# A change to a kernel

A Trainium2 kernel in raw Bass. Each change is traced through the code before it is run; then its result is given, and at the end why.

## The inputs

From the reference program:

~~~python
D_MODEL = 1024
BATCH = 1
SEQ = 512
DEPTH = 2
D_FF = 4 * D_MODEL
NORM_EPS = 1e-6
N_EVEN = (DEPTH + 1) // 2
N_ODD = DEPTH // 2
GDN_HEADS = 8
GDN_HEAD_DIM = 64
GDN_WIDTH = GDN_HEADS * GDN_HEAD_DIM
GDN_CONV = 4
GDN_CHUNK = 64
SC_WIDTH = D_MODEL - GDN_WIDTH
SC_CONV = 3
EVEN_IN = 4 * GDN_WIDTH + 2 * GDN_HEADS + 3 * SC_WIDTH
NSA_HEADS = 16
NSA_HEAD_DIM = D_MODEL // NSA_HEADS
NSA_KV_GROUPS = 4
NSA_HPG = NSA_HEADS // NSA_KV_GROUPS
NSA_KV_WIDTH = NSA_KV_GROUPS * NSA_HEAD_DIM
CMP_BLOCK = 32
CMP_STRIDE = 16
CMP_HIDDEN = 256
SEL_BLOCK = 64
N_SELECT = 16
WINDOW = 512
Q_BLOCK = 128
ODD_IN = NSA_HEADS * NSA_HEAD_DIM + 6 * NSA_KV_WIDTH + 3 * NSA_HEADS
ROPE_THETA = 500000.0
ROPE_DIM = NSA_HEAD_DIM // 4
N_HEADS = D_MODEL // 128
QK_NOPE_DIM = 64
QK_ROPE_DIM = 32
QK_HEAD_DIM = QK_NOPE_DIM + QK_ROPE_DIM
V_HEAD_DIM = 64
ATTN_WIDTH = N_HEADS * V_HEAD_DIM
Q_LORA_RANK = D_MODEL // 4
KV_LORA_RANK = D_MODEL // 4
ROPE_THETA_2 = 10000.0
N_BRANCHES = 2
def setup_inputs(seed=0):
    out = dict(first_inputs(seed))
    for name, value in second_inputs(seed + 1).items():
        if name != "x":
            out[name + "_2"] = value
    return out
def setup_inputs(seed=0):
    import zlib
    import numpy as np
    out = dict(_drawn_inputs(seed))
    spreads = {}
    factors = {'mix_norm': 4.146,
     'mlp_norm': 5.125,
     'final_norm': 5.281,
     'ev_o_norm': 8.0,
     'od_cmp_pos': 3.553,
     'norm_g_2': 4.035,
     'q_latent_g_2': 8.0,
     'kv_latent_g_2': 8.0,
     'w_uq_2': 3.502,
     'q_head_g_2': 8.0,
     'k_head_g_2': 8.0,
     'b_merge_2': 7.545}
    for name, (base, spread) in spreads.items():
        noise = np.random.default_rng([zlib.crc32(name.encode()), seed]).standard_normal(out[name].shape)
        drawn = base * np.exp(spread * noise) if base else spread * noise
        out[name] = jnp.asarray(drawn.astype(out[name].dtype))
    for name, factor in factors.items():
        out[name] = (out[name] * factor).astype(out[name].dtype)
    return out
~~~

## The kernel

This version passes the check below. Parts that the changes do not touch are left out, as marked.

~~~python
import numpy as np
from concourse import mybir
F32 = mybir.dt.float32
F32R = mybir.dt.float32r
BF16 = mybir.dt.bfloat16
ACT = mybir.ActivationFunctionType
ALU = mybir.AluOpType
AX = mybir.AxisListType.X
P = 128
T = 512
D = 1024
KT = D // P
NT = T // P
FF_PARTS = 4
RING = 3
TILES = 8
# ... lines 17 to 20 left out
N_CMP = T // 16
# ... lines 22 to 25 left out
FK = T // 2 // P
# ... lines 27 to 36 left out
NSA_STEPS = [(0, (0, 1)), (1, (0, 1)), (2, (0,)), (2, (1,)), (3, (0,)), (3, (1,))]
NSA_ITEMS = [(j, qt, brs) for j in range(8) for qt, brs in NSA_STEPS]
NSA_LAST = len(NSA_STEPS) - 1
def columns(widths):
    at, out = 0, {}
# ... lines 42 to 50 left out
PARAMS, PARAMS_N = columns([
# ... lines 52 to 57 left out
AB_ROWS = 40
def rope_rows(theta, rot, base, width):
    f4 = np.float32
    half = rot // 2
    inv = (f4(theta) ** (-np.arange(half, dtype=f4) / f4(half))).astype(f4)
    ang = np.arange(T, dtype=f4)[None, :] * inv[:, None]
    cos, sin, part = np.ones((P, T), f4), np.zeros((P, T), f4), np.zeros((P, P), f4)
# ... lines 65 to 73 left out
def constant_arrays():
# ... lines 75 to 84 left out
    cos, sin, _ = rope_rows(10000.0, MLA_ROPE, 0, MLA_ROPE)
    sin = np.where(np.arange(P)[:, None] % MLA_ROPE < MLA_ROPE // 2, -sin, sin)
    ang = 2 * np.pi * (np.arange(P)[:, None] * np.arange(P)[None, :] % P) / P
    norm = 1.0 / np.sqrt(T * P)
# ... lines 89 to 92 left out
def stream_of(inp):
# ... lines 94 to 96 left out
    def add(tiles):
        tiles = list(tiles)
        assert len(tiles) % TILES == 0
        for n in range(0, len(tiles), TILES):
            blocks.append(np.concatenate(tiles[n:n + TILES], 1))
    def out_major(w):
# ... lines 103 to 112 stand in the diff
    ab[:, 0:GDN_H], ab[:, 32:32 + GDN_H] = w[:, 2048:2056], w[:, 2056:2064]
    blocks.append(pad(np.concatenate([ab[k:k + P] for k in range(0, D, P)], 1), TILES * P))
    for first in (512, 0, 1024, 1536):
        add(out_major(w[:, first:first + 512]))
    for m in range(4):
        for first in (2064 + 512, 2064 + 1024, 2064):
# ... lines 119 to 133 left out
    for key, half in NSA_FRONT:
# ... lines 135 to 152 left out
        for part in (ckv, cq, kpe, uf):
# ... lines 154 to 162 left out
        add(b for k in range(FK) for part in (dft_even, dft_odd) for b in in_major(part[k * P:(k + 1) * P]))
        pa, pf = out_major(inp["w_attn_proj_2"][l]), out_major(inp["w_fourier_proj_2"][l])
# ... lines 165 to 172 left out
    def put(name, a, n=0):
        at = PARAMS[name][0] + n
        out[:a.shape[0], at:at + a.shape[1]] = a
# ... lines 176 to 197 left out
        gain = inp["q_head_g_2"][l]
# ... lines 199 to 201 left out
        gain = inp["k_head_g_2"][l]
# ... lines 203 to 208 left out
GDN_TILES = [("qkv", i) for i in QKV_ORDER] + [("z", i) for i in range(4)]\
# ... lines 210 to 224 left out
ROOTS_AT = {4: (4, 1), 6: (6, 3), 14: (0, 5), 17: (2, 7)}
# ... lines 226 to 234 left out
    if key[0] in ("kk1", "kk2", "qk"):
        return [(key[0], 2 * key[1] + s) for s in range(2)]
    if key[0] in ("y5", "d5"):
# ... lines 238 to 243 left out
        NSA_FRONT += [(("q", 3 + 4 * kv + 2 * m), 0)] if 2 * kv + m < 3 else []
NSA_FRONT = [((("ks", 0), half) if key == ("q", 8) else (key, half)) for key, half in NSA_FRONT]
# ... lines 246 to 251 stand in the diff
    def use(key, pool):
        b = pool * GEMM_BANKS + turn[pool] % 4
        turn[pool] += 1
        take(key, b, key in early or pool == 1 and key[0] not in ("lat", "hs2", "kpe"))
    def take(key, b, announced=True):
        bank[key] = (b, uses[b], fills[b])
        uses[b] += 1
        fills[b] += announced
    def take_pair(key, b):
        take(key, b)
        beside[key] = uses[b + 1]
    def gemm(keys, blocks, pool=0, apart=False):
        nonlocal at
        if apart:
            early.update(keys[:-1])
        for key in keys:
# ... lines 268 to 273 stand in the diff
        for key in keys:
            split[key] = len(split)
    def norm(n):
        scratch("ssq", n)
        if n != "final":
            splits(*[("h", n, k) for k in range(KT)])
    def each(name, *rest, n):
# ... lines 281 to 291 stand in the diff
        gemm([tile], 1)
        for k in range(KT):
# ... lines 294 to 321 left out
    for key, half in NSA_FRONT:
# ... lines 323 to 339 left out
        for key in keys:
# ... lines 341 to 349 left out
    for l in range(LAYERS2):
# ... lines 351 to 355 left out
        for which in (1, 0):
# ... lines 357 to 380 left out
        for m in range(KT):
            each("ga", l, m, n=1)
            each("gf", l, m, n=1)
# ... lines 384 to 390 stand in the diff
    at = (nc.sbuf_base + 63) // 64 * 64
    top = nc.sbuf_usable_end
    def put(name, shape, offset, dtype=F32):
        size = (4 * int(np.prod(shape[1:])) + 31) // 32 * 32
        assert offset + size <= top, (name, offset + size - top)
        return nc.alloc_sbuf_tensor_at(name, shape, dtype, offset=offset), offset + size
    c.x, at = put("x", [P, KT, T], at)
    c.raw, at = put("raw", [P, RING, TILES * P], at)
    c.w_hi, at = put("w_hi", [P, RING, TILES * P], at, F32R)
    c.w_lo, at = put("w_lo", [P, RING, TILES * P], at, F32R)
    c.stage, at = put("stage", [P, 3, T], at)
    c.common, at = put("common", [P, COMMON_N], at)
    c.params, at = put("params", [P, PARAMS_N], at)
    c.tiny, at = put("tiny", [P, 64], at)
    c.norm_r, _ = put("norm_r", [P, 2, T], at, F32R)
    c.norm, at = put("norm", [P, 2, T], at)
    at_rstd = at
    c.XT, _ = put("XT", [P, 2, T], at)
    c.rope_x, _ = put("rope_x", [P, 3, T], at)
    c.rstd, at = put("rstd", [P, 2, T], at)
    c.sq, at = put("sq", [P, 2, T], at)
    at = (at + 63) // 64 * 64
    phase = at
    at += 4 * max(PHASE_N, PHASE0_N + 2 * T)
    at = (at + 63) // 64 * 64
    c.phase0, _ = put("phase0", [P, PHASE0_N], phase)
    c.eg, _ = put("eg", [P, 2, T], phase + 4 * PHASE0_N)
    c.phase1, _ = put("phase1", [P, PHASE1_N], phase)
    c.phase2, _ = put("phase2", [P, PHASE2_N], phase)
    tail = (top - 2 * 32768) // 64 * 64
    h, a, local = tail, tail + 32768, at
    c.h_hi, _ = put("h_hi", [P, KT, T], h, F32R)
    c.h_lo, _ = put("h_lo", [P, KT, T], h + 16384, F32R)
    c.a_hi, _ = put("a_hi", [P, KT, T], a, F32R)
# ... lines 425 to 431 stand in the diff
    c.z, o = put("z", [P, 4, T], o)
    c.Ld, _ = put("Ld", [P, GDN_H * NT, BASE], o)
    c.MT, o = put("MT", [P, 2, T], o)
    c.Ls, _ = put("Ls", [P, BASE, BASE], o)
    c.kbe, o = put("kbe", [P, NT, P], o)
    c.vtok, o = put("vtok", [P, NT, P], o)
    c.outer, _ = put("outer", [P, BASE * BASE // 4], o)
    c.Y5, o = put("Y5", [P, 8 * 32], o)
    c.Y6, o = put("Y6", [P, 8 * 64], o)
    c.inv, _ = put("inv", [P, BASE, BASE], o)
    c.invT, _ = put("invT", [P, BASE, BASE], o + 4096)
# ... lines 443 to 446 left out
    c.gc_row, _ = put("gc_row", [P, T], o)
# ... lines 448 to 451 left out
    c.S, o = put("S", [P, 4, P], h)
# ... lines 453 to 456 left out
    c.AT0, _ = put("AT0", [P, 4, T], a)
    c.AT1, _ = put("AT1", [P, 4, T], a + 16384)
# ... lines 459 to 485 left out
    c.v2, _ = put("v2", [P, NT, T], local)
    c.z_a, _ = put("z_a", [P, 4, T], o)
    c.z_f, _ = put("z_f", [P, 4, T], o + 8192)
    c.cn_hi, o = put("cn_hi", [P, 4, T], o, F32R)
    c.cn_lo, o = put("cn_lo", [P, 4, T], o, F32R)
    c.d_hi, _ = put("d_hi", [P, FK, FG, 2 * P], o, F32R)
    c.d_lo, _ = put("d_lo", [P, FK, FG, 2 * P], o + 8192, F32R)
    c.m_hi, _ = put("m_hi", [P, KT, T], o, F32R)
    c.m_lo, _ = put("m_lo", [P, KT, T], o + 16384, F32R)
    c.q2_r, _ = put("q2_r", [P, MLA_H, T], o, F32R)
    c.q2, o = put("q2", [P, MLA_H, T], o)
    c.k2_r, _ = put("k2_r", [P, 4, T], o, F32R)
    c.k2, o = put("k2", [P, 4, T], o)
    c.k2_pe_r, _ = put("k2_pe_r", [P, 2, T], o, F32R)
    c.k2_pe, o = put("k2_pe", [P, 2, T], o)
    c.k_hi, _ = put("k_hi", [P, 4, T], a, F32R)
    c.q_hi, _ = put("q_hi", [P, 4, T], a + 16384, F32R)
    odd = [put("u_odd_0", [P, 2, T // 2], o)[0]]
    c.q_root, _ = put("q_root", [P, NT, MLA_H], o + 2048)
    o += 4096
    c.head_t, _ = put("head_t", [P, 2, T], a + 16384)
# ... lines 507 to 514 left out
    c.sig, _ = put("sig", [P, 4, T], local)
    c.probT2, _ = put("probT2", [P, 2, 2, T], a + 8192)
    c.kpe, _ = put("kpe", [P, T], a + 8192 + 4096)
    c.k_root, _ = put("k_root", [P, 4, T], a)
    c.kn = [far[:, 0, :], far[:, 1, :], c.probT2[:, 0, 0, :], c.probT2[:, 0, 1, :]]
    assert o <= tail, o - tail
    c.u_f, _ = put("u_f", [P, 4, T], a + 16384 + 8192)
def add_semaphores(nc, ctx, c):
    def sem(name):
        return ctx.enter_context(nc.semaphore(name))
    c.raw_loaded = [sem(f"raw_loaded_{i}") for i in range(RING)]
    c.bank_filled = [sem(f"bank_filled_{i}") for i in range(8)]
    c.bank_read = [sem(f"bank_read_{i}") for i in range(8)]
# ... lines 528 to 533 left out
    c.phase2_loaded = sem("phase2_loaded")
    c.out_written = sem("out_written")
# ... lines 536 to 546 stand in the diff
    c.norm_sum = sem("norm_sum")
    c.norm_ready = sem("norm_ready")
# ... lines 549 to 607 left out
def program_tensor(pe, nc, c, block, bank, split, beside, early):
    mm = nc.tensor.matmul
    ident, ones = c.common[:, 0:P], c.common[:, P:2 * P]
    sums = [0]
    def claim(key):
        b, n, _ = bank[key]
# ... lines 614 to 617 left out
        b, n, _ = bank[key]
# ... lines 619 to 625 left out
    def read(key):
        b, n, _ = bank[key]
        pe.wait_ge(c.bank_read[b], n + 1)
    def three(out, w_hi, w_lo, x_hi, x_lo, first, last):
        mm(out, w_hi, x_lo, start=first, stop=False)
        mm(out, w_lo, x_hi, start=False, stop=False)
        return mm(out, w_hi, x_hi, start=False, stop=last)
    def gemm(key, x_hi, x_lo, tile0=0, needs=None, cols=T, view=None, beside=None, width=P):
        out = claim(key)[0:width, 0:cols]
        if view:
            out = view(out)
        for k in range(len(x_hi)):
            b, t = block[key][0] + (tile0 + k) // TILES, (tile0 + k) % TILES
            if k == 0 or t == 0:
                pe.wait_ge(c.w_lo_ready, b + 1)
            if needs:
                needs(k)
            w = slice(t * width, t * width + width)
            ins = three(out, c.w_hi[:, b % RING, w], c.w_lo[:, b % RING, w], x_hi[k], x_lo[k],
                        k == 0, k == len(x_hi) - 1)
            if t == TILES - 1:
                ins.then_inc(c.block_used, 1)
            elif key in early and k == len(x_hi) - 1:
                ins.then_inc(fill(key), 1)
            if beside:
                beside(k)
    def token_major(keys, x_hi, x_lo, n_in, needs=None, beside=None):
        outs = [claim(key) for key in keys]
        first, last = block[keys[0]]
        for k in range(n_in):
            b, half = first + k // 2, k % 2
# ... lines 657 to 669 left out
    def sum_squares(key, over, n=1, rows=P):
        out = claim(key)
        for k in range(n):
            i = sums[0]
            pe.wait_ge(c.sq_ready, i + 1)
            mm(out[0:rows, :], over, c.sq[0:rows, i % 2, :], start=k == 0, stop=k == n - 1).then_inc(c.sq_used, 1)
            sums[0] += 1
    def norm_sum(n):
# ... lines 678 to 680 left out
        mm(out[:, :], ones, c.norm[:, i % 2, :], start=True, stop=True).then_inc(fill(("ssq", n)), 1)
    def tiles(t, n=KT, first=0):
        return [t[:, first + k, :] for k in range(n)]
    def parted(*key, first=0):
# ... lines 685 to 697 stand in the diff
    k0 = {n: c.phase0[:, a:a + w] for n, (a, w) in PHASE0.items()}
    chunks = [slice(ch * P, ch * P + P) for ch in range(NT)]
    pair = [slice(64 * s, 64 * s + 64) for s in range(2)]
    low, high = pair
# ... lines 702 to 817 left out
        gemm(tile, h_hi, h_lo, beside=beside_tile(t))
# ... lines 819 to 896 left out
    for key, half in NSA_FRONT:
# ... lines 898 to 904 left out
        ins = mm(out[:, tt:tt + 1], c.norm[0:1, NORMS.index(2) % 2, tt * P:tt * P + P], ones[0:1, 0:1], start=True, stop=True)
# ... lines 906 to 909 left out
        ins = nc.tensor.transpose(out[:, 48 * tt:48 * tt + 48], c.gate_row[0:48, tt * P:tt * P + P], ident[0:48, 0:48])
    ins.then_inc(fill(("gateT",)), 1)
    pa = {n: c.params[:, a:a + w] for n, (a, w) in PARAMS.items()}
# ... lines 913 to 916 left out
        ins = mm(out[:, 0:P], pa["cmp_k_w2"][:, k * P:k * P + P], c.hid_k[:, k, :], start=k == 0, stop=k == 1)
# ... lines 918 to 1010 left out
    for l in range(LAYERS2):
# ... lines 1012 to 1122 left out
        for k in range(FK):
            for g in range(FG):
# ... lines 1125 to 1128 left out
                if k == 0:
                    ins = mm(out[0:1, P:2 * P], c.u_f[:, g, T // 2:T // 2 + 1], k2["dft_d"][:, 0:P], start=False, stop=True,
                             skip_group_check=True)
                ins.then_inc(fill(key), 1)
        outs = [claim(("f", l, g)) for g in range(FG)]
        first = block[("f", l, 0)][0]
        for k in range(FK):
            pe.wait_ge(c.w_lo_ready, first + k + 1)
            slot, last = (first + k) % RING, k == FK - 1
# ... lines 1138 to 1154 left out
def x_final(eng, c, bank, n, k):
    if n == 0:
        eng.wait_ge(c.x_loaded[k // 2], 16)
        return
    if n == 4:
        eng.wait_ge(c.final_ready, k + 1)
        return
    key = {1: ("out", 0, k), 2: ("down", 0, FF_PARTS - 1, k), 3: ("out", 1, k), "final": ("down", 1, FF_PARTS - 1, k),
           5: ("out2", 0, k)}[n]
    b, use, _ = bank[key]
    eng.wait_ge(c.bank_read[b], use + 1)
def norm_gain(c, pa, n, k):
    if n == "final":
        return c.tiny[:, 24 + k:25 + k]
    name, first = {0: ("mix_norm", 0), 1: ("mlp_norm", 0), 2: ("mix_norm", KT), 3: ("mlp_norm", KT), 5: ("norm2", KT)}[n]
    return pa[name][:, first + k:first + k + 1]
def by_phase(row):
    return row.rearrange("p (h c) -> p h c", h=8)
def block_positions(pa):
# ... lines 1174 to 1180 stand in the diff
    eps = pa["eps"]
    count = {"w": 0, "sq": 0, "used": 0, "rstd": 0, "step": 0, "norm_sq": 0}
    reader = [None, None]
    def weights(upto):
        while count["w"] <= min(upto, n_blocks - 1):
            b = count["w"]
            act.wait_ge(c.raw_loaded[b % RING], 16 * (b // RING + 1))
# ... lines 1188 to 1193 stand in the diff
        weights(block[key][1] + 2)
        if key in early:
            return filled(key)
        act.wait_ge(c.block_used, block[key][1] + 1)
        return c.psum[bank[key][0]]
    def filled(key):
        b, _, n = bank[key]
        act.wait_ge(c.bank_filled[b], n + 1)
        return c.psum[b]
    def read(key):
        b, n, _ = bank[key]
        act.wait_ge(c.bank_read[b], n + 1)
    def release(key):
        return c.bank_read[bank[key][0]]
    def step(ins):
        ins.then_inc(c.scalar_step, 1)
        count["step"] += 1
        act.wait_ge(c.scalar_step, count["step"])
# ... lines 1212 to 1216 left out
    def square(src, rows=P):
# ... lines 1218 to 1220 left out
    def log_mean(dst, key, width, n=1, rows=P):
# ... lines 1222 to 1226 left out
        for key, out in zip(keys, outs):
            log_mean(out, key, width, n)
        for key, out in zip(keys, outs):
# ... lines 1230 to 1232 left out
    def hi(key, dst, after=None):
        if after:
            read(after)
        elif key in source:
            act.wait_ge(c.split_src, source[key] + 1)
        f(dst, c.stage[:, split[key] % 3, :], ACT.Copy).then_inc(c.split_hi, 1)
    def norm_square(n, k):
        slot = NORMS.index(n) % 2
        if k == 0:
            dst = c.norm[:, slot, :]
        else:
            i = count["norm_sq"]
            dst = square_buffer(i, c.norm_sum, i + 1)
            count["norm_sq"] += 1
        f(dst, c.x[:, k, :], ACT.Square).then_inc(c.norm_sq, 1)
    def norm_hi(n, k):
        f(c.h_hi[:, k, :], c.x[:, k, :], ACT.Copy, scale=norm_gain(c, pa, n, k)).then_inc(c.split_hi, 1)
# ... lines 1250 to 1254 left out
    def norm_root(n):
        out = c.norm[:, NORMS.index(n) % 2, :]
        f(out, filled(("ssq", n))[:, :], ACT.Ln, bias=eps, scale=1.0 / D).then_inc(release(("ssq", n)), 1)
        read(("ssq", n))
        f(out, out, ACT.Exp, scale=-0.5).then_inc(c.norm_ready, 1)
    def products_before_norm(n, *key):
        for m in range(KT):
            passed(*key, m)
# ... lines 1263 to 1281 stand in the diff
            else:
                products_before_norm((2, "final")[layer], "down", layer, q)
# ... lines 1284 to 1365 left out
        last = GDN_TILES[t - 1] if t else ("",)
# ... lines 1367 to 1419 left out
    def step_hi(ch):
        key, cols = ("ya", ch), slice(ch * P, ch * P + P)
        read(("o", ch))
        f(c.a_hi[:, 0:4, cols], c.stage[:, split[key] % 3, :].rearrange("p (a i) -> p a i", a=4), ACT.Copy).then_inc(c.split_hi, 1)
    def step_root(ch):
        log_mean(c.on_r[:, :], ("on", ch), GDN_D)
        read(("on", ch))
        f(c.on_r[:, :], c.on_r[:, :], ACT.Exp, scale=-0.5).then_inc(c.on_root, 1)
# ... lines 1428 to 1434 left out
    for m in range(NT, KT):
        passed("outb", m)
        if m == NT + 1:
# ... lines 1438 to 1444 stand in the diff
    read(("gl_gates",))
    f(c.gate_row[0:48, :], c.gate_row[0:48, :], ACT.Sigmoid).then_inc(c.gate_ready, 1)
    act.wait_ge(c.kc_pad, 2)
    for kv in range(2):
        f(by_phase(c.kc_hi[:, kv, 4, :])[:, :, 0:2], block_positions(pa), ACT.Copy).then_inc(c.kc_hi_ready, 1)
# ... lines 1450 to 1461 left out
    def gather(i):
        key, rows = rope_tiles[i]
# ... lines 1464 to 1470 left out
    for kv in range(2):
        for m in range(2):
# ... lines 1473 to 1475 left out
            dst, src = c.hid_k[:, m, :], out[:, 0:P]
            if kv:
                dst = c.hid_v[:, m, :].rearrange("p (g n c) -> p g n c", g=4, n=4)
                src = src.rearrange("p (g c) -> p g c", g=4).unsqueeze(2).to_broadcast([P, 4, 4, N_CMP])
# ... lines 1480 to 1483 left out
    key = ("kcb",)
    act.wait_ge(c.kcb_clear, 1)
    for s in range(2):
        rows = slice(64 * s, 64 * s + 64)
        src = filled(key)[rows, 0:P].rearrange("p (n s c) -> p n s c", s=2, c=N_CMP)[:, :, s]
        ins = f(c.kcb[rows, :, s, :], src, ACT.Copy)
# ... lines 1490 to 1496 left out
        key = ("pcT", qt)
        f(c.pcT[:, :, qt * P:(qt + 1) * P], filled(key)[:, :].rearrange("p (i q) -> p i q", i=4), ACT.Copy)\
            .then_inc(release(key), 1)
    first = block[("v", 0)][0]
# ... lines 1501 to 1527 left out
    for i in range(len(NSA_ITEMS) + 3):
        if 2 <= i < len(NSA_ITEMS) + 2:
            key, (_, qt, brs) = ("t1", i - 2), NSA_ITEMS[i - 2]
            n, end = i - 2, len(brs) * (qt + 1) * P
# ... lines 1532 to 1544 left out
        if i >= 4 and (i - 4) % len(NSA_STEPS) == NSA_LAST:
            j = (i - 4) // len(NSA_STEPS)
            act.wait_ge(c.attn_out, j + 1)
            f(c.a_hi[:, j, :], c.psum[bank[("o1", j)][0]][:, :], ACT.Copy).then_inc(c.attn_hi, 1)
# ... lines 1549 to 1555 stand in the diff
        first = block[("ckv", l, 0)][1]
        weights(first + 2)
# ... lines 1558 to 1622 left out
        key, q_root = ("hs2", l, "q"), c.q_root[:, :, :].rearrange("p n h -> p (n h)")
# ... lines 1624 to 1627 left out
        f(q_root, q_root, ACT.Exp, scale=-0.5).then_inc(c.q_root_ready, 1)
# ... lines 1629 to 1675 left out
        for m in range(KT):
            for branch, name in enumerate(("ga", "gf")):
# ... lines 1678 to 1680 left out
                f(gate, gate, ACT.Sigmoid, bias=pa["merge"][:, at:at + 1]).then_inc(c.sig_ready, 1)
# ... lines 1682 to 1685 left out
        if l < LAYERS2 - 1:
            products_before_norm(5 + l, "out2", l)
# ... lines 1688 to 1694 stand in the diff
    pa = {n: c.params[:, a:a + w] for n, (a, w) in PARAMS.items()}
    ident = c.common[:, 0:P]
    count = {"step": 0, "rstd": 0, "norm_sq": 0, "norm_sum": 0}
    def product(key):
        if key in early:
            return filled(key)
        dve.wait_ge(c.block_used, block[key][1] + 1)
        return c.psum[bank[key][0]]
    def filled(key):
        b, _, n = bank[key]
        dve.wait_ge(c.bank_filled[b], n + 1)
        return c.psum[b]
    def read(key):
        b, n, _ = bank[key]
        dve.wait_ge(c.bank_read[b], n + 1)
    def release(key):
        return c.bank_read[bank[key][0]]
    def step(ins):
        ins.then_inc(c.vector_step, 1)
        count["step"] += 1
        dve.wait_ge(c.vector_step, count["step"])
    def rstd(rows=P):
# ... lines 1717 to 1719 left out
    def stage(key, writes=True):
# ... lines 1721 to 1723 left out
    def lo(key, hi, dst):
        dve.wait_ge(c.split_hi, split[key] + 1)
        tt_op(dst, stage(key, False), hi.bitcast(F32), ALU.subtract).then_inc(c.split_lo, 1)
# ... lines 1727 to 1731 left out
    def norm_add(n, k):
        count["norm_sq"] += 1
        if k > 1:
            add_square(NORMS.index(n) % 2)
    def add_square(slot):
# ... lines 1737 to 1740 left out
        tt_op(c.norm[:, slot, :], c.norm[:, slot, :], c.sq[:, i % 2, :], ALU.add).then_inc(c.norm_sum, 1)
# ... lines 1742 to 1746 left out
    def sums_before_norm(n, *key):
        for m in range(KT):
            add_to_x((*key, m), m)
            if m:
                norm_lo(n, m - 1)
                norm_add(n, m)
        norm_lo(n, KT - 1)
        norm_add(n, KT)
# ... lines 1755 to 1772 stand in the diff
    v.memset(c.X[:, :, :], 0.0).then_inc(c.x_clear, 1)
    dve.wait_ge(c.params_loaded, 16)
# ... lines 1775 to 1781 left out
    key = ("ab",)
    tt_op(x_row, product(key)[ab, :], r[ab, :], ALU.mult).then_inc(release(key), 1)
# ... lines 1784 to 1950 left out
    def step_lo(ch):
        key, cols = ("ya", ch), slice(ch * P, ch * P + P)
# ... lines 1953 to 1983 left out
    add_to_x(("outb", NT + 1), NT + 1)
# ... lines 1985 to 1991 stand in the diff
    v.memset(c.kcb[:, :, :, :], 0.0).then_inc(c.kcb_clear, 1)
    r = root(2)
    key = ("gl_gates",)
    tt_op(c.gate_row[0:48, :], product(key)[0:48, :], r[0:48, :], ALU.mult).then_inc(release(key), 1)
    dve.wait_ge(c.kc_pad, 2)
    for n in range(5):
        if n < 4:
            kv, i = n // 2, n % 2
            bank_key = (("kc", "vc")[kv], i)
            tt_op(stage(("kc", kv, i)), product(bank_key)[:, :], r, ALU.mult).then_inc(release(bank_key), 1)
        if n:
# ... lines 2003 to 2009 left out
            for g in range(2):
                for s in range(2):
                    rows = slice(64 * s, 64 * s + 64)
                    hi_part, lo_part = [by_phase(t[rows, kv, 2 * i + g, :])[:, :, 0:N_CMP].rearrange("p h c -> p c h")
# ... lines 2014 to 2017 left out
    for key, half in NSA_FRONT:
        if key[0] == "q":
            stt(c.q[:, key[1], :], product(key)[:, :], NSA_D ** -0.5, r, ALU.mult, ALU.mult).then_inc(release(key), 1)
        if half:
            i, n = 2 * key[1] + key[2], 5 * N_CMP
            out, low = product(key), c.rope_t[:, i, 0:n]
# ... lines 2024 to 2086 left out
    for i in range(len(NSA_ITEMS) + 2):
        if i < len(NSA_ITEMS):
            key, (_, qt, brs) = ("s1", i), NSA_ITEMS[i]
            n, end = len(brs), (qt + 1) * P
# ... lines 2091 to 2094 left out
        if 1 <= i <= len(NSA_ITEMS):
# ... lines 2096 to 2098 left out
            w, end = 2 * len(brs), (qt + 1) * P
# ... lines 2100 to 2104 left out
                    v.tensor_scalar(e, e, c.nb[:, n % 4, m:m + 1], c.gate[:, qt, g:g + 1], ALU.mult, ALU.mult)\
                        .then_inc(c.prob_ready, 1)
# ... lines 2107 to 2113 stand in the diff
    r = root("final")
    for k in range(KT):
        stt(c.x[:, k, :], c.x[:, k, :], pa["final_norm"][:, k:k + 1], r, ALU.mult, ALU.mult).then_inc(c.final_ready, 1)
# ... lines 2117 to 2119 left out
    for l in range(LAYERS2):
# ... lines 2121 to 2123 left out
        for i in LATENTS:
            key = (("cq", "ckv")[i // 2], l, i % 2)
            tt_op(c.c[:, i, :], product(key)[:, :], r, ALU.mult).then_inc(release(key), 1)
# ... lines 2127 to 2132 left out
        t0, t1 = c.head_t[pe_rows, 0, :], c.head_t[pe_rows, 1, :]
# ... lines 2134 to 2256 left out
        for m in range(KT + 1):
            if m < KT:
# ... lines 2259 to 2268 left out
                tt_op(stage(("m", l, m)), g[0], g[1], ALU.add).then_inc(c.split_src, 1)
# ... lines 2270 to 2276 left out
def rope_keys_hi(c, l):
    return [c.k_pe_hi[:, :], c.norm_r[:, 1 - NORMS.index(4 + l) % 2, :]]
def squares_before(l):
# ... lines 2280 to 2286 stand in the diff
        c = Core()
        c.in_common, c.in_phase0, c.in_phase1, c.in_phase2, c.in_params = in_common, in_phase0, in_phase1, in_phase2, in_params
# ... lines 2289 to 2292 left out
        c.row_dram = nc.dram_tensor("row_dram", [2 * GDN_H, T], F32)[:, :]
# ... lines 2294 to 2297 left out
        def _(sp):
            for i in range(KT // 2):
                if i == 1:
                    sp.dma_start(c.raw[:, 0, 0:TILES * AB_ROWS], in_weights[0][:, 0:TILES * AB_ROWS]).then_inc(c.raw_loaded[0], 16)
                sp.dma_start(c.x[:, 2 * i:2 * i + 2, :], in_x[2 * i * P:2 * (i + 1) * P, :].rearrange("(k p) t -> p k t", p=P))\
                    .then_inc(c.x_loaded[i], 16)
            for b in range(1, RING):
                sp.dma_start(c.raw[:, b, :], in_weights[b]).then_inc(c.raw_loaded[b], 16)
# ... lines 2306 to 2316 stand in the diff
                bnk, use, _ = bank[("out2", LAYERS2 - 1, m)]
                sp.wait_ge(c.bank_read[bnk], use + 1)
                sp.dma_start(out[m * P:m * P + P, :], c.x[:, m, :]).then_inc(c.out_written, 16)
            sp.wait_ge(c.out_written, 16 * KT)
        @blocks.gpsimd
        def _(pool):
# ... lines 2323 to 2344 stand in the diff
def kernel(**inputs):
# ... lines 2346 to 2359 left out
~~~

## The check

Each version is built for the chip and then run in the instruction-level simulator with its race detector on. The run must end, and the outputs must be finite and agree with the reference within bounds. A version can fail by a data race, a semaphore race, a deadlock, NaN or inf, wrong values, a read of memory that it has not written, or a refusal by the build. The simulator fills memory that was never written with NaN and refuses most reads of bytes that still belong to an earlier tile.

## Change 1, to the kernel above

~~~diff
--- before.py
+++ after.py
@@ -103,10 +103,16 @@
         return [w[k:k + P, m:m + P] for m in range(0, w.shape[1], P) for k in range(0, w.shape[0], P)]
     def in_major(w):
         return [w[k:k + P, m:m + P] for k in range(0, w.shape[0], P) for m in range(0, w.shape[1], P)]
+    def by_pairs(w):
+        for g in range(w.shape[1] // (2 * P)):
+            for first in range(0, w.shape[0] // P, 4):
+                for out, into in ((1, 0), (0, 0), (0, 1), (1, 1)):
+                    for k in (first, first + 2):
+                        yield w[(k + into) * P:(k + into + 1) * P, (2 * g + out) * P:(2 * g + out + 1) * P]
     def mlp(layer):
         up, down = inp["w_up"][layer], inp["w_down"][layer]
         for q in range(FF_PARTS):
-            add(out_major(up[:, q * D:(q + 1) * D]))
+            add(by_pairs(up[:, q * D:(q + 1) * D]))
             add(out_major(down[q * D:(q + 1) * D]))
     w = inp["ev_w_in"][0]
     ab = np.zeros((D, AB_ROWS), w.dtype)
@@ -246,6 +252,13 @@
 BESIDE_V = [[("pcT", n) for n in range(NT) if k == (0, 1, 3, 5)[n]] + [("rope", 2)] * (k == 1) for k in range(KT)]
 ROPE_QUERIES = {0: (0,), 1: (1,)}
 NORMS = [0, 1, 2, 3, "final", 4, 5]
+HALF = T // 2
+PAIRS = KT // 2
+W_S1, W_11, W_12, W_22, W_S2, W_S3, W_S4 = range(7)
+X_11, X_21, X_22, X_T1, X_T2, X_T3, X_T4 = range(7)
+SEVEN = [("p1", W_11, X_11), ("p2", W_12, X_21), ("p3", W_S4, X_22), ("p6", W_S2, X_T2), ("p7", W_S3, X_T3),
+         ("p5", W_S1, X_T1), ("p4", W_22, X_T4)]
+SUM_BLOCK = 2 * P
 def plan_core():
     block, bank, split, beside, early = {}, {}, {}, {}, set()
     uses, fills, turn, at = [0] * 8, [0] * 8, [0, 0], 0
@@ -268,6 +281,10 @@
             block[key] = (at, at + blocks - 1)
             use(key, pool)
         at += blocks
+    def at_block(n):
+        nonlocal at
+        at += n
+        return at - n
     def scratch(*key):
         use(key, 1)
     def splits(*keys):
@@ -281,11 +298,21 @@
         for m in range(n):
             gemm([(name, *rest, m)], 1)
     def mlp(layer):
-        norm(2 * layer + 1)
+        scratch("ssq", 2 * layer + 1)
+        splits(*[(part, 2 * layer + 1, i) for i in range(PAIRS) for part in ("hx", "ht")])
         for q in range(FF_PARTS):
-            each("up", layer, q, n=KT)
+            for g in range(PAIRS):
+                block[("up", layer, q, g)] = (at_block(2), 0)
+                for n, (name, _, _) in enumerate(SEVEN):
+                    b = 4 * (g % 2) + n // 2
+                    if n % 2 == 0:
+                        beside[("up", layer, q, g, b)] = uses[b]
+                    take(("up", layer, q, g, name), b, n < len(SEVEN) - 1)
             splits(*[("a", layer, q, m) for m in range(KT)])
-            each("down", layer, q, n=KT)
+            for m in range(KT):
+                key = ("down", layer, q, m)
+                block[key] = (at_block(1),) * 2
+                take(key, m % 4, False)
     norm(0)
     gemm([("ab",)], 1)
     for t, tile in enumerate(GDN_TILES):
@@ -384,7 +411,8 @@
             gemm([("ya2", l, m), ("yf2", l, m)], 1, apart=True)
             splits(("m", l, m))
         each("out2", l, n=KT)
-    return block, bank, split, beside, early, at
+    sums = [block[key][0] + n for key in block if key[0] == "up" for n in range(2)]
+    return block, bank, split, beside, early, at, sums
 class Core:
     pass
 def place(nc, c):
@@ -425,7 +453,17 @@
     c.a_lo, _ = put("a_lo", [P, KT, T], a + 16384, F32R)
     room = tail - local
     assert room > 0
-    c.relu, _ = put("relu", [P, 2, T], local)
+    c.raw_s, o = put("raw_s", [P, RING, 3 * SUM_BLOCK], local)
+    c.w_hi_s, o = put("w_hi_s", [P, RING, 3 * SUM_BLOCK], o, F32R)
+    c.w_lo_s, o = put("w_lo_s", [P, RING, 3 * SUM_BLOCK], o, F32R)
+    c.relu, o = put("relu", [P, 2, T], o)
+    c.part, o = put("part", [P, 3, HALF], o)
+    c.first, o = put("first", [P, 2, HALF], o)
+    c.t_sum, o = put("t_sum", [P, 4, HALF], o)
+    hs = a - 2 * 4 * PAIRS * 7 * HALF
+    assert o <= hs, o - hs
+    c.hs_hi, o = put("hs_hi", [P, PAIRS, 7, HALF], hs, F32R)
+    c.hs_lo, _ = put("hs_lo", [P, PAIRS, 7, HALF], o, F32R)
     c.qkv, o = put("qkv", [P, 12, T], local)
     c.wT, _ = put("wT", [P, 4, T], local + 4 * 2048)
     c.u, _ = put("u", [P, 4, T], local + 8 * 2048)
@@ -536,11 +574,14 @@
     c.w_hi_ready = sem("w_hi_ready")
     c.w_lo_ready = sem("w_lo_ready")
     c.block_used = sem("block_used")
+    c.weight_sums = sem("weight_sums")
+    c.t_ready = sem("t_ready")
     c.split_src = sem("split_src")
     c.split_hi = sem("split_hi")
     c.split_lo = sem("split_lo")
     c.vector_step = sem("vector_step")
     c.scalar_step = sem("scalar_step")
+    c.relu_ready = sem("relu_ready")
     c.sq_ready = sem("sq_ready")
     c.sq_used = sem("sq_used")
     c.norm_sq = sem("norm_sq")
@@ -685,13 +726,38 @@
         return lambda k: pe.wait_ge(c.split_lo, split[(*key, first + k)] + 1)
     h_hi, h_lo = tiles(c.h_hi), tiles(c.h_lo)
     a_hi, a_lo = tiles(c.a_hi), tiles(c.a_lo)
+    def weight_block(i):
+        hi, lo = (c.w_hi, c.w_lo) if i < 4 else (c.w_hi_s, c.w_lo_s)
+        return hi, lo, (i if i < 4 else i - 4) * SUM_BLOCK
+    def seven(layer, q, g, half, first):
+        b = block[("up", layer, q, g)][0] + half
+        pe.wait_ge(c.w_lo_ready, b + 1)
+        for n, (name, w, x) in enumerate(SEVEN):
+            key = ("up", layer, q, g, name)
+            bnk, hi, lo, at = bank[key][0], *weight_block(w)
+            if half == 0 and n % 2 == 0:
+                pe.wait_ge(c.bank_read[bnk], beside[("up", layer, q, g, bnk)])
+            out = c.psum[bnk][:, n % 2 * HALF:n % 2 * HALF + HALF]
+            for k in range(2):
+                i, cols = 2 * half + k, slice(at + k * P, at + k * P + P)
+                if first:
+                    pe.wait_ge(c.split_lo, split[("ht" if x >= X_T1 else "hx", 2 * layer + 1, i)] + 1)
+                w_hi, w_lo, x_hi, x_lo = hi[:, b % RING, cols], lo[:, b % RING, cols], c.hs_hi[:, i, x, :], c.hs_lo[:, i, x, :]
+                mm(out, w_hi, x_lo, start=half == k == n % 2 == 0, stop=False, skip_group_check=True)
+                mm(out, w_lo, x_hi, start=False, stop=False, skip_group_check=True)
+                ins = mm(out, w_hi, x_hi, start=False, stop=half == k == 1, skip_group_check=True)
+            if n == len(SEVEN) - 1:
+                ins.then_inc(c.block_used, 1)
+            elif half:
+                ins.then_inc(c.bank_filled[bnk], 1)
     def mlp(layer):
         n = 2 * layer + 1
         for q in range(FF_PARTS):
-            for m in range(KT):
-                gemm(("up", layer, q, m), h_hi, h_lo, needs=parted("h", n) if q == m == 0 else None)
-                if q == m == 0:
+            for g in range(PAIRS):
+                seven(layer, q, g, 0, q == g == 0)
+                if q == g == 0:
                     norm_sum(n)
+                seven(layer, q, g, 1, q == g == 0)
             for m in range(KT):
                 gemm(("down", layer, q, m), a_hi, a_lo, needs=parted("a", layer, q) if m == 0 else None)
     gemm(("ab",), h_hi, h_lo, needs=parted("h", 0), width=AB_ROWS)
@@ -1174,7 +1240,7 @@
     return pa["cmp_pos"].rearrange("p (c h) -> p h c", c=2)
 def source_numbers(split):
     return {key: n for n, key in enumerate(k for k in split if k[0] in ("cn", "m"))}
-def program_scalar(act, nc, c, block, bank, split, early, n_blocks):
+def program_scalar(act, nc, c, block, bank, split, early, n_blocks, sums):
     f = nc.scalar.activation
     source = source_numbers(split)
     pa = {n: c.params[:, a:a + w] for n, (a, w) in PARAMS.items()}
@@ -1188,6 +1254,9 @@
             if b >= RING:
                 act.wait_ge(c.block_used, b - RING + 1)
             n = TILES * (P if b else AB_ROWS)
+            if b in sums:
+                act.wait_ge(c.weight_sums, sums.index(b) + 1)
+                f(c.w_hi_s[:, b % RING, :], c.raw_s[:, b % RING, :], ACT.Copy)
             f(c.w_hi[:, b % RING, 0:n], c.raw[:, b % RING, 0:n], ACT.Copy).then_inc(c.w_hi_ready, 1)
             count["w"] += 1
     def product(key):
@@ -1263,19 +1332,48 @@
             if m:
                 norm_tile(n, m - 1)
         norm_tile(n, KT - 1)
+    def pair_hi(n, k):
+        x_final(act, c, bank, n, k)
+        i, gain = k // 2, norm_gain(c, pa, n, k)
+        if k % 2:
+            f(c.hs_hi[:, i, X_21:X_22 + 1, :].rearrange("p b t -> p (b t)"), c.x[:, k, :], ACT.Copy, scale=gain).then_inc(c.split_hi, 1)
+        else:
+            f(c.hs_hi[:, i, X_11, :], c.x[:, k, 0:HALF], ACT.Copy, scale=gain)
+        norm_square(n, k)
+    def sums_hi(n, i):
+        act.wait_ge(c.t_ready, (n // 2) * PAIRS + i + 1)
+        f(c.hs_hi[:, i, X_T1:X_T4 + 1, :].rearrange("p b t -> p (b t)"), c.t_sum[:, :, :].rearrange("p b t -> p (b t)"), ACT.Copy)\
+            .then_inc(c.split_hi, 1)
+    def products_before_pairs(n, *key):
+        for m in range(KT):
+            passed(*key, m)
+            if m:
+                pair_hi(n, m - 1)
+                if m % 2 == 0:
+                    sums_hi(n, m // 2 - 1)
+        pair_hi(n, KT - 1)
+        sums_hi(n, PAIRS - 1)
     def passed(*key):
         weights(block[key][1] + 2)
     def mlp(layer):
-        weights(block[("up", layer, 0, 0)][1] + 2)
+        weights(block[("up", layer, 0, 0)][0] + 2)
         norm_root(2 * layer + 1)
+        def squared(q, g):
+            for m in (2 * g, 2 * g + 1):
+                key = ("a", layer, q, m)
+                act.wait_ge(c.relu_ready, (layer * FF_PARTS + q) * KT + m + 1)
+                act.wait_ge(c.split_lo, split[key] - 2)
+                step(f(c.stage[:, split[key] % 3, :], c.relu[:, m % 2, :], ACT.Square))
+                hi(key, c.a_hi[:, m, :])
         for q in range(FF_PARTS):
-            for m in range(KT):
-                up, key, i = ("up", layer, q, m), ("a", layer, q, m), (layer * FF_PARTS + q) * KT + m
-                passed(*up)
-                read(up)
-                act.wait_ge(c.split_lo, split[key] - 2)
-                step(f(c.stage[:, split[key] % 3, :], c.relu[:, i % 2, :], ACT.Square))
-                hi(key, c.a_hi[:, m, :])
+            for g in range(PAIRS):
+                key = ("up", layer, q, g, "p1")
+                weights(block[key[:4]][0] + 2)
+                if g:
+                    squared(q, g - 1)
+                weights(block[key[:4]][0] + 3)
+                f(c.first[:, g % 2, :], filled(key)[:, 0:HALF], ACT.Copy).then_inc(release(key), 1)
+            squared(q, PAIRS - 1)
             if q < FF_PARTS - 1:
                 for m in range(KT):
                     passed("down", layer, q, m)
@@ -1438,7 +1536,7 @@
             step_root(NT - 1)
     step_hi(NT - 1)
     act.dma_start(c.phase1[:, :], c.in_phase1).then_inc(c.phase1_loaded, 16)
-    products_before_norm(1, "out", 0)
+    products_before_pairs(1, "out", 0)
     mlp(0)
     weights(block[("gl_gates",)][1] + 2)
     norm_root(2)
@@ -1549,7 +1647,7 @@
     act.wait_ge(c.attn_out, 8)
     f(c.a_hi[:, 7, :], c.psum[bank[("o1", 7)][0]][:, :], ACT.Copy).then_inc(c.attn_hi, 1)
     act.dma_start(c.phase2[:, :], c.in_phase2).then_inc(c.phase2_loaded, 16)
-    products_before_norm(3, "out", 1)
+    products_before_pairs(3, "out", 1)
     act.wait_ge(c.gain_ready, 1)
     mlp(1)
     for l in range(LAYERS2):
@@ -1688,7 +1786,7 @@
         else:
             for m in range(KT):
                 passed("out2", l, m)
-def program_vector(dve, nc, c, block, bank, split, early):
+def program_vector(dve, nc, c, block, bank, split, early, sums):
     v = nc.vector
     tt_op, stt = v.tensor_tensor, v.scalar_tensor_tensor
     source = source_numbers(split)
@@ -1755,18 +1853,124 @@
     def add_to_x(key, m):
         out = product(key)
         tt_op(c.x[:, m, :], c.x[:, m, :], out[:, :], ALU.add).then_inc(release(key), 1)
+    def marked(ins):
+        ins.then_inc(c.vector_step, 1)
+        count["step"] += 1
+        return count["step"]
+    def after(n):
+        dve.wait_ge(c.vector_step, n)
+    def weight_sums(b):
+        slot = b % RING
+        part = [c.raw[:, slot, n * SUM_BLOCK:(n + 1) * SUM_BLOCK] for n in range(4)]
+        part += [c.raw_s[:, slot, n * SUM_BLOCK:(n + 1) * SUM_BLOCK] for n in range(3)]
+        dve.wait_ge(c.raw_loaded[slot], 16 * (b // RING + 1))
+        tt_op(part[W_S3], part[W_11], part[W_S1], ALU.subtract)
+        s1 = marked(tt_op(part[W_S1], part[W_S1], part[W_22], ALU.add))
+        yield
+        after(s1)
+        s2 = marked(tt_op(part[W_S2], part[W_S1], part[W_11], ALU.subtract))
+        yield
+        after(s2)
+        tt_op(part[W_S4], part[W_12], part[W_S2], ALU.subtract).then_inc(c.weight_sums, 1)
+        yield
+    def all_sums(b):
+        for _ in weight_sums(b):
+            pass
+    def input_sums(n, i):
+        g1, g2 = [norm_gain(c, pa, n, 2 * i + s) for s in range(2)]
+        x1, x2, t = c.x[:, 2 * i, :], c.x[:, 2 * i + 1, :], c.t_sum
+        if n == 3 or i:
+            dve.wait_ge(c.split_lo, split[("ht", n, i - 1)] + 1 if i else split[("ht", 1, PAIRS - 1)] + 1)
+        v.tensor_scalar(c.part[:, 0, :], x1[:, 0:HALF], g1, None, ALU.mult)
+        gained = marked(v.tensor_scalar(c.part[:, 1, :], x1[:, HALF:T], g1, None, ALU.mult))
+        after(gained)
+        t1 = marked(tt_op(t[:, 0, :], c.part[:, 1, :], c.part[:, 0, :], ALU.subtract))
+        stt(t[:, 2, :], x2[:, HALF:T], g2, c.part[:, 1, :], ALU.mult, ALU.subtract)
+        after(t1)
+        t2 = marked(stt(t[:, 1, :], x2[:, HALF:T], g2, t[:, 0, :], ALU.mult, ALU.subtract))
+        after(t2)
+        stt(t[:, 3, :], x2[:, 0:HALF], g2, t[:, 1, :], ALU.mult, ALU.subtract).then_inc(c.t_ready, 1)
+    def pair_lo(n, i):
+        dve.wait_ge(c.split_hi, split[("hx", n, i)] + 1)
+        for k, src, rows in ((2 * i, c.x[:, 2 * i, 0:HALF], slice(X_11, X_11 + 1)), (2 * i + 1, c.x[:, 2 * i + 1, :], slice(X_21, X_22 + 1))):
+            hi_part, lo_part = [t[:, i, rows, :].rearrange("p b t -> p (b t)") for t in (c.hs_hi, c.hs_lo)]
+            ins = stt(lo_part, src, norm_gain(c, pa, n, k), hi_part.bitcast(F32), ALU.mult, ALU.subtract)
+        ins.then_inc(c.split_lo, 1)
+    def sums_lo(n, i):
+        dve.wait_ge(c.split_hi, split[("ht", n, i)] + 1)
+        tt_op(c.hs_lo[:, i, X_T1:X_T4 + 1, :], c.t_sum[:, :, :], c.hs_hi[:, i, X_T1:X_T4 + 1, :].bitcast(F32), ALU.subtract)\
+            .then_inc(c.split_lo, 1)
+    def sums_before_pairs(n, *key):
+        first = block[("up", n // 2, 0, 0)][0]
+        last = block[(*key, KT - 1)][1]
+        for m in range(KT):
+            add_to_x((*key, m), m)
+            if m % 2:
+                input_sums(n, m // 2)
+            if m:
+                norm_add(n, m)
+            if m % 2 == 0 and m:
+                pair_lo(n, m // 2 - 1)
+                sums_lo(n, m // 2 - 1)
+            b = block[(*key, m)][1] + RING
+            if b >= first and (m == KT - 1 or block[(*key, m + 1)][1] + RING > b):
+                all_sums(b)
+        norm_add(n, KT)
+        pair_lo(n, PAIRS - 1)
+        sums_lo(n, PAIRS - 1)
     def mlp(layer, next_norm):
         r = root(2 * layer + 1)
+        def low(q, m):
+            lo(("a", layer, q, m), c.a_hi[:, m, :], c.a_lo[:, m, :])
+        def rectified(m):
+            y = c.relu[:, m % 2, :]
+            stt(y, y, 0.0, r, ALU.max, ALU.mult).then_inc(c.relu_ready, 1)
         for q in range(FF_PARTS):
-            for m in range(KT + 1):
-                if m < KT:
-                    i, key = (layer * FF_PARTS + q) * KT + m, ("up", layer, q, m)
-                    stt(c.relu[:, i % 2, :], product(key)[:, :], 0.0, r, ALU.max, ALU.mult).then_inc(release(key), 1)
-                if m:
-                    lo(("a", layer, q, m - 1), c.a_hi[:, m - 1, :], c.a_lo[:, m - 1, :])
+            for g in range(PAIRS):
+                first = block[("up", layer, q, g)][0]
+                end = block[("up", layer, q, PAIRS - 1)][0] + 2
+                ahead = [weight_sums(b) if b < end else iter(()) for b in (first + RING, first + RING + 1)]
+                key = {name: ("up", layer, q, g, name) for name, _, _ in SEVEN}
+                y1, y2, p1 = c.relu[:, 0, :], c.relu[:, 1, :], c.first[:, g % 2, :]
+                def out(name):
+                    n = [name for name, _, _ in SEVEN].index(name)
+                    return filled(key[name])[:, n % 2 * HALF:n % 2 * HALF + HALF]
+                if g:
+                    low(q, 2 * g - 2)
+                next(ahead[0], None)
+                if g:
+                    low(q, 2 * g - 1)
+                next(ahead[0], None)
+                next(ahead[0], None)
+                read(key["p1"])
+                tt_op(y1[:, 0:HALF], out("p2"), p1, ALU.add).then_inc(release(key["p2"]), 1)
+                u2 = marked(tt_op(c.part[:, 0, :], out("p6"), p1, ALU.add))
+                after(u2)
+                u3 = marked(tt_op(c.part[:, 1, :], out("p7"), c.part[:, 0, :], ALU.add))
+                dve.wait_ge(c.bank_filled[bank[key["p5"]][0]], bank[key["p5"]][2] + 1)
+                u4 = marked(tt_op(c.part[:, 2, :], out("p5"), c.part[:, 0, :], ALU.add))
+                after(u3)
+                tt_op(y2[:, HALF:T], out("p5"), c.part[:, 1, :], ALU.add).then_inc(release(key["p5"]), 1)
+                after(u4)
+                y1_full = marked(tt_op(y1[:, HALF:T], out("p3"), c.part[:, 2, :], ALU.add))
+                next(ahead[1], None)
+                after(y1_full)
+                rectified(0)
+                dve.wait_ge(c.block_used, first + 2)
+                n, b = 6, bank[key["p4"]][0]
+                y2_full = marked(tt_op(y2[:, 0:HALF], c.psum[b][:, 0:HALF], c.part[:, 1, :], ALU.add))
+                next(ahead[1], None)
+                after(y2_full)
+                rectified(1)
+                next(ahead[1], None)
+            low(q, KT - 2)
+            low(q, KT - 1)
             if q < FF_PARTS - 1:
                 for m in range(KT):
                     add_to_x(("down", layer, q, m), m)
+                    b = block[("down", layer, q, m)][1] + RING
+                    if b in sums:
+                        all_sums(b)
             else:
                 sums_before_norm(next_norm, "down", layer, q)
     v.memset(c.XT[:, :, :], 0.0).then_inc(c.x_clear, 1)
@@ -1985,7 +2189,7 @@
     step_lo(NT - 1)
     for m in range(NT + 2, KT):
         add_to_x(("outb", m), m)
-    sums_before_norm(1, "out", 0)
+    sums_before_pairs(1, "out", 0)
     mlp(0, 2)
     v.memset(c.kc_hi[:, :, :, :].bitcast(F32), 0.0).then_inc(c.kc_pad, 1)
     v.memset(c.kc_lo[:, :, :, :].bitcast(F32), 0.0).then_inc(c.kc_pad, 1)
@@ -2107,7 +2311,7 @@
         if i >= 5 and (i - 5) % len(NSA_STEPS) == NSA_LAST:
             out_parts((i - 5) // len(NSA_STEPS))
     out_parts(7)
-    sums_before_norm(3, "out", 1)
+    sums_before_pairs(3, "out", 1)
     tt_op(c.tiny[:, 24:24 + KT], pa["final_norm"], pa["norm2"][:, 0:KT], ALU.mult).then_inc(c.gain_ready, 1)
     dve.wait_ge(c.gain_ready, 1)
     mlp(1, "final")
@@ -2280,7 +2484,7 @@
     return 8 + 4 + l * (4 + 1 + 4 + 6)
 def build(nc, in_x, in_weights, in_common, in_phase0, in_phase1, in_phase2, in_params, out):
     from contextlib import ExitStack
-    block, bank, split, beside, early, n_blocks = plan_core()
+    block, bank, split, beside, early, n_blocks, sums = plan_core()
     assert in_weights.shape[0] == n_blocks, (in_weights.shape, n_blocks)
     ctx = ExitStack()
     with ctx:
@@ -2306,11 +2510,7 @@
             sp.dma_start(c.common[:, :], c.in_common).then_inc(c.common_loaded, 16)
             sp.dma_start(c.params[:, PARAMS_FIRST:], c.in_params[:, PARAMS_FIRST:]).then_inc(c.params_rest, 16)
             sp.dma_start(c.phase0[:, :], c.in_phase0).then_inc(c.phase0_loaded, 16)
-            with sp.Fori(1, n_blocks // RING) as turn:
-                for slot in range(RING):
-                    sp.wait_ge(c.w_lo_ready, (turn - 1) * RING + slot + 1)
-                    sp.dma_start(c.raw[:, slot, :], in_weights[turn * RING + slot]).then_inc(c.raw_loaded[slot], 16)
-            for b in range(n_blocks // RING * RING, n_blocks):
+            for b in range(RING, n_blocks):
                 sp.wait_ge(c.w_lo_ready, b - RING + 1)
                 sp.dma_start(c.raw[:, b % RING, :], in_weights[b]).then_inc(c.raw_loaded[b % RING], 16)
             for m in range(KT):
@@ -2323,22 +2523,19 @@
             def low_part(slot, n=TILES * P):
                 return nc.gpsimd.tensor_tensor(c.w_lo[:, slot, 0:n], c.raw[:, slot, 0:n], c.w_hi[:, slot, 0:n].bitcast(F32),
                                                ALU.subtract)
-            for b in range(RING):
+            def low_sums(slot):
+                nc.gpsimd.tensor_tensor(c.w_lo_s[:, slot, :], c.raw_s[:, slot, :], c.w_hi_s[:, slot, :].bitcast(F32), ALU.subtract)
+            for b in range(n_blocks):
                 pool.wait_ge(c.w_hi_ready, b + 1)
-                low_part(b, TILES * (P if b else AB_ROWS)).then_inc(c.w_lo_ready, 1)
-            with pool.Fori(1, n_blocks // RING) as turn:
-                for slot in range(RING):
-                    pool.wait_ge(c.w_hi_ready, turn * RING + slot + 1)
-                    low_part(slot).then_inc(c.w_lo_ready, 1)
-            for b in range(n_blocks // RING * RING, n_blocks):
-                pool.wait_ge(c.w_hi_ready, b + 1)
-                low_part(b % RING).then_inc(c.w_lo_ready, 1)
+                if b in sums:
+                    low_sums(b % RING)
+                low_part(b % RING, TILES * (P if b else AB_ROWS)).then_inc(c.w_lo_ready, 1)
         @blocks.scalar
         def _(act):
-            program_scalar(act, nc, c, block, bank, split, early, n_blocks)
+            program_scalar(act, nc, c, block, bank, split, early, n_blocks, sums)
         @blocks.vector
         def _(dve):
-            program_vector(dve, nc, c, block, bank, split, early)
+            program_vector(dve, nc, c, block, bank, split, early, sums)
         @blocks.tensor
         def _(pe):
             program_tensor(pe, nc, c, block, bank, split, beside, early)
~~~

### Trace

1. Hunks in order.
 - `by_pairs` reorders the up weights.
 - `SEVEN`, `W_*` and `X_*` are new tables.
 - `plan_core`'s `mlp` gives each up pair 2 blocks and seven PSUM keys, and down takes bank `m % 4`. `sums` is returned.
 - `place` adds `raw_s`, `w_hi_s`, `w_lo_s`, `part`, `first`, `t_sum`, `hs_hi`, `hs_lo`.
 - New semaphores are `weight_sums`, `t_ready`, `relu_ready`.
 - The tensor engine gains `seven`.
 - The scalar engine gains the `w_hi_s` copy, `pair_hi`, `sums_hi`, `squared` and the `p1` copy.
 - The vector engine gains `weight_sums`, `input_sums`, `pair_lo`, `sums_lo` and the recombination.
 - The SP and GpSimd loops are unrolled, and `low_sums` is added.

2. Weight layout. `by_pairs` yields (out, into) = (1,0), (0,0), (0,1), (1,1), two tiles each. Parts 0..3 are therefore A21, A11, A12, A22, each 256 columns. Eight tiles make one block, and two blocks cover K pairs 0,1 and 2,3. `seven` uses `i = 2 * half + k`, which agrees.

3. Is the algebra right? The weight sums are S3 = A11-A21, S1 = A21+A22 in place, S2 = S1-A11, S4 = A12-S2. The input sums are T1 = B12-B11, T3 = B22-B12, T2 = B22-T1, and index 3 holds B21-T2, the negated T4. Outputs: Y11 = p1+p2; U2 = p1+p6; U3 = U2+p7; U4 = U2+p5; Y22 = U3+p5; Y12 = U4+p3; Y21 = U3+p4, with the sign matching the negated T4. The values hold.

4. Accumulation flags. `start=half == k == n % 2 == 0` is true only for half 0, k 0, even n. The Trainium skill's PSUM page says that the flag clears the bank's written bits, and that later matmuls overwrite where bits are clear. So p1 starts bank 0, p2 overwrites columns 256:512 first and then adds; half 1 adds to both. p4 alone starts bank 3. Correct.

5. Space. `raw_s`, `w_hi_s`, `w_lo_s` take 3*768*4 = 9216 bytes each, 27648 together. Adding 4096 + 3072 + 2048 + 4096 gives 40960. `hs_hi` and `hs_lo` take 28672 each, starting 57344 below `a`, which is 24576 below `tail`. The requirement is 65536 bytes between `local` and `tail`, checked by `assert o <= hs`. Sizes before `local` depend on left-out lines, so the total cannot be formed.

6. Input side. Scalar trip m=2 does `pair_hi(1)`, raising `split_hi` for hx0, then `sums_hi(0)`, which waits `t_ready` 1; vector trip m=1 raised it in `input_sums`. Vector m=2 then does `pair_lo(0)` and `sums_lo(0)`. At m=3, `input_sums(1)` overwrites `t_sum` after waiting for ht0's `split_lo`, which follows the scalar read through `split_hi`. The last trip leaves pair 3 to the calls after the loop. Both orders match the plan's hx, ht, hx, ht.

7. Weight prefetch. With F the first up block, layer 1 has out blocks F-8..F-1 and m=5,6,7 sum F, F+1, F+2; in layer 0 two out keys share a block, so m=3,5,7 sum them. At g=0 `ahead` covers F+3, F+4; at g=1 F+5, F+6; at g=2 F+7 only, since F+8 equals `end`. Down blocks m=5,6,7 cover the next three, so `weight_sums` counts agree with `sums.index(b) + 1`. Overwriting `raw_s` is ordered: `raw_loaded` for b follows `w_lo_ready` for b-3, which follows `low_sums`. This part does not stall.

8. Bank bookkeeping in `plan_core`. Each key goes through `take`, where `uses[b] += 1`. For g=0: p1, p2 use bank 0; p3, p6 bank 1; p7, p5 bank 2; p4 bank 3. With u1 uses of bank 1 beforehand, g=0 leaves `uses[1]` = u1+2. g=1 uses banks 4-7. At g=2, `beside[("up", layer, q, g, b)] = uses[b]` records u1+2 for bank 1.

9. Who raises `bank_read`? Scalar: `f(c.first[:, g % 2, :], filled(key)[:, 0:HALF], ACT.Copy).then_inc(release(key), 1)` for p1. Vector: `.then_inc(release(key["p2"]), 1)` and `.then_inc(release(key["p5"]), 1)`. The reads of p6, p7, p3 and p4 are wrapped in `marked`, whose body is `ins.then_inc(c.vector_step, 1)` and nothing on `bank_read`. `rectified` raises `relu_ready` only. Bank 0 gets 2 of 2, bank 1 gets 0 of 2, bank 2 gets 1 of 2, bank 3 gets 0 of 1.

10. Could another line make up the count? `release(key)` is the only printed source for these banks, and the new mlp bodies on all three engines are fully printed. The tensor engine raises only `block_used` and `bank_filled`. During the mlp no other phase's key is read. Nothing makes it up.

11. Running it: g=0 waits for values before the mlp and passes; g=1 likewise on banks 4-7. At g=2, half 0, n=0, bank 0 has its two releases. At n=2 the line `pe.wait_ge(c.bank_read[bnk], beside[("up", layer, q, g, bnk)])` needs u1+2 on bank 1, which stays at u1. TensorE stops. Vector waits for g=2's p1 copy, scalar for block use or `bank_filled`; SP and GpSimd run out of blocks. A hang on every schedule.

12. Another suspicion: half 1 raises `bank_filled` after p1 and goes straight to p2 in the same bank, while scalar may copy p1; p7 against p5 is the same for vector, because the explicit p5 wait stands after the p7 read. The PSUM page warns that two engines in one bank and quadrant collide even on disjoint columns. Nothing orders these reads against those writes. It is a real chip hazard and would be met at g=0, but whether this check reports disjoint columns of one bank is not shown.

13. Weighing: the missing `bank_read` increments stop the first mlp at its third pair with certainty. The shared-bank accesses come earlier but count only if the detector works by bank. The forecast is a deadlock, with the bank conflict as the alternative.

Verdict before the run: it deadlocks (chance of passing: 3 in 100).

### Result

The version failed with a data race.

~~~text
RaceCondition: Single-core race (core 0)
READ(x_49) without proper synchronization with prior op WRITE(x_49) which is DVE instruction #311, but this READ is only synchronized with DVE instructions through #308.
Prior Instruction I-5147 : DVE TensorTensor wait:S[bank_filled_1]>=3 out=[dt.float32@x_49_set:[[4096, 128], [1, 512]]] in=[dt.float32@x_49_set:[[4096, 128], [1, 512]], dt.float32@banks0_set+512:[[1024, 128], [1, 512]]] op=AluOpType.add  update:S[bank_read_1]++1
Current Instruction I-5150 : DVE TensorScalarPtr out=[dt.float32@part_75_set:[[768, 128], [1, 256]]] in=[dt.float32@x_49_set:[[4096, 128], [1, 256]], dt.float32@params_55_set+20:[[572, 128], [1, 1]]] op0=AluOpType.mult reverse0=False op1=AluOpType.bypass reverse1=False apply_transpose=False is_tensor_scalar_addr=False is_scalar_tensor_tensor=False is_tensor_tensor_scan=False negate_second_output=False 
~~~

## Trying a fix

DVE #311 is `add_to_x` of `x[:, 0, :]`, releasing bank 1. The message's current instruction is the first `tensor_scalar` of `input_sums(1, 0)`, reading `x[:, 0, 0:256]` into `part`. Its known DVE work ends at #308: for n = 1, i = 0 the only wait is skipped, and program order does not publish a write. The new call after the second add set this off; later sums read equally fresh tiles. A repair must wait for both adds; `x_final` already does this by `bank_read`, without another semaphore. Steps 9 and 11 also hold: p3, p6, p7 and p4 owe releases. Those increments can replace `vector_step`. Bank 1's first release, by p6, meets `read(key["p3"])`, its second `read(key["p6"])`. Step 12's reads must follow p2 and p5.

~~~diff
--- before.py
+++ after.py
@@ -1373,5 +1373,5 @@
                     squared(q, g - 1)
                 weights(block[key[:4]][0] + 3)
-                f(c.first[:, g % 2, :], filled(key)[:, 0:HALF], ACT.Copy).then_inc(release(key), 1)
+                f(c.first[:, g % 2, :], filled((*key[:4], "p2"))[:, 0:HALF], ACT.Copy).then_inc(release(key), 1)
             squared(q, PAIRS - 1)
             if q < FF_PARTS - 1:
@@ -1880,4 +1880,6 @@
         g1, g2 = [norm_gain(c, pa, n, 2 * i + s) for s in range(2)]
         x1, x2, t = c.x[:, 2 * i, :], c.x[:, 2 * i + 1, :], c.t_sum
+        for s in range(2):
+            x_final(dve, c, bank, n, 2 * i + s)
         if n == 3 or i:
             dve.wait_ge(c.split_lo, split[("ht", n, i - 1)] + 1 if i else split[("ht", 1, PAIRS - 1)] + 1)
@@ -1945,21 +1947,21 @@
                 read(key["p1"])
                 tt_op(y1[:, 0:HALF], out("p2"), p1, ALU.add).then_inc(release(key["p2"]), 1)
-                u2 = marked(tt_op(c.part[:, 0, :], out("p6"), p1, ALU.add))
-                after(u2)
-                u3 = marked(tt_op(c.part[:, 1, :], out("p7"), c.part[:, 0, :], ALU.add))
+                tt_op(c.part[:, 0, :], out("p6"), p1, ALU.add).then_inc(release(key["p6"]), 1)
+                read(key["p3"])
                 dve.wait_ge(c.bank_filled[bank[key["p5"]][0]], bank[key["p5"]][2] + 1)
+                tt_op(c.part[:, 1, :], out("p7"), c.part[:, 0, :], ALU.add).then_inc(release(key["p7"]), 1)
                 u4 = marked(tt_op(c.part[:, 2, :], out("p5"), c.part[:, 0, :], ALU.add))
-                after(u3)
+                read(key["p7"])
                 tt_op(y2[:, HALF:T], out("p5"), c.part[:, 1, :], ALU.add).then_inc(release(key["p5"]), 1)
                 after(u4)
-                y1_full = marked(tt_op(y1[:, HALF:T], out("p3"), c.part[:, 2, :], ALU.add))
+                tt_op(y1[:, HALF:T], out("p3"), c.part[:, 2, :], ALU.add).then_inc(release(key["p3"]), 1)
                 next(ahead[1], None)
-                after(y1_full)
+                read(key["p6"])
                 rectified(0)
                 dve.wait_ge(c.block_used, first + 2)
                 n, b = 6, bank[key["p4"]][0]
-                y2_full = marked(tt_op(y2[:, 0:HALF], c.psum[b][:, 0:HALF], c.part[:, 1, :], ALU.add))
+                tt_op(y2[:, 0:HALF], c.psum[b][:, 0:HALF], c.part[:, 1, :], ALU.add).then_inc(release(key["p4"]), 1)
                 next(ahead[1], None)
-                after(y2_full)
+                read(key["p4"])
                 rectified(1)
                 next(ahead[1], None)
~~~

Both adds finish before `input_sums` reads their tiles. Each pair now gives its four banks 2, 2, 2 and 1 releases, matching `take`, so the third pair and the down products can claim them. Waiting for p2 and p5 needs only TensorE, which waits for no reader there, so no cycle appears. The remaining risks are overlaid storage whose earlier readers stand in left-out lines, and the in-place `W_S1` overwrite directly after a read. These leave moderate confidence. Chance of passing: 66 in 100.

The patched version passed the check.

The pass confirms that the version with all hunks together meets the check; it was not run on a chip. No run tested the added releases or the bank waits alone. The patch cures the race: `x_final` puts both adds before the sums. The try asked for more than the race needed, and later sums were not equally exposed: `x2` is first read after `after(gained)`, whose op follows the second add, and from i = 1 on the `split_lo` wait for `sums_lo(n, i - 1)` already stands after the write of `x1`. Only `x1` at i = 0, for n = 1 and n = 3, had no such wait. It gives up the overlap of the p1 copy with p2's last products, and of the p7 read with p5's. That the down products can claim the banks rests on left-out lines of `claim`.

## Why change 1 failed

A vector read of bytes that the same engine has just written needs a wait or an explicit drain that orders it after that write; the check demands it, and the VectorE page agrees that the DRAIN after every op gives no such safety. That page found one intervening op enough, so the chip's outcome here, with the second add between, is unclear. Before the change `input_sums` did not exist; the likely reader, `norm_lo`, is left out and probably waited on `split_hi`, as `pair_lo` does.

The trace in hindsight. Step 6 left the fault out. It says "vector trip m=1 raised it in `input_sums`" and checks `t_ready`, `split_hi`, the reuse of `t_sum` and the order of the splits. It never asked who wrote the `c.x` that `input_sums` reads, and so took vector program order as completion. The author's own `after(gained)`, between vector ops in the same function, showed the need.

Steps 8 to 11 hold by the code: bank 1 would hang at g=2. No run shows that, since the race came first, so the deadlock that step 13 forecasts is not the fault that was met. The patched version gives p3, p4, p6 and p7 a release each. Step 12's shared-bank hazard was not run alone either; in the patched version the p1 copy waits for p2's fill and the p7 read for p5's.

To carry over. When a change adds a vector read of a tile that the same engine has just updated, find the wait or explicit drain that orders it after that write: a wait can be on the write's own increment, on the increment of a later compute op of the same engine, as `after(gained)` is for `x2`, or on a semaphore that another engine raises after waiting for such an increment. Program order does not supply it, nor does another engine's wait that is not signalled back.
